# A change to a kernel

A Trainium2 kernel in raw Bass. Each change is traced through the code before it is run; then its result is given, and at the end why.

## The inputs

From the reference program:

~~~python
D_MODEL = 1024
BATCH = 1
SEQ = 512
DEPTH = 1
DEC_BATCH = 8
DEC_SEQ = 16
PAST_LEN = 512
CHUNK = 64
D_CONV = 1024
CONV_W = 3
N_RET_HEADS = 4
RET_DK = 256
RET_DV = 512
D_RET_QK = N_RET_HEADS * RET_DK
D_RET_V = N_RET_HEADS * RET_DV
D_FF = 2816
ROPE_BASE = 10000.0
LN_EPS = 1e-5
GN_EPS = 1e-6
ALPHA = (2 * DEPTH) ** 0.25
BETA = (8 * DEPTH) ** -0.25
SPLITS = (D_CONV, D_CONV, D_CONV, D_RET_QK, D_RET_QK, D_RET_V, D_RET_V, D_MODEL, D_MODEL)
D_IN = sum(SPLITS)
kernel_name = "hybrid_shortconv_retention_macaron_deepnorm_step"
_drawn_inputs = setup_inputs
def setup_inputs(seed: int = 0) -> dict:
    key = jax.random.key(seed)
    ks = jax.random.split(key, 24)
    f32 = jnp.float32
    def nrm(k, shape, scale):
        return jax.random.normal(k, shape, f32) * scale
    def gain(k):
        return 1.0 + nrm(k, (DEPTH, D_MODEL), 0.02)
    def bias(k):
        return nrm(k, (DEPTH, D_MODEL), 0.02)
    col_scale = jnp.concatenate([
        jnp.full((n,), BETA if i in (2, 5) else 1.0, f32) for i, n in enumerate(SPLITS)])
    return {
        "x_prompt": nrm(ks[0], (BATCH, SEQ, D_MODEL), 1.0),
        "x_sample": nrm(ks[1], (DEC_BATCH, DEC_SEQ, D_MODEL), 1.0),
        "cache_conv": nrm(ks[2], (DEPTH, DEC_BATCH, CONV_W - 1, D_CONV), 1.0),
        "state_ret": nrm(ks[3], (DEPTH, DEC_BATCH, N_RET_HEADS, RET_DK, RET_DV), 1.0),
        "ln1_g": gain(ks[4]),
        "ln1_b": bias(ks[5]),
        "ffn1_w_up": nrm(ks[6], (DEPTH, D_MODEL, 2 * D_FF), D_MODEL ** -0.5),
        "ffn1_w_down": nrm(ks[7], (DEPTH, D_FF, D_MODEL), BETA * D_FF ** -0.5),
        "w_in": nrm(ks[8], (DEPTH, D_MODEL, D_IN), D_MODEL ** -0.5) * col_scale,
        "conv_w": nrm(ks[9], (DEPTH, CONV_W, D_CONV), CONV_W ** -0.5),
        "w_conv_br": nrm(ks[10], (DEPTH, D_CONV, D_MODEL), BETA * D_CONV ** -0.5),
        "w_ret_br": nrm(ks[11], (DEPTH, D_RET_V, D_MODEL), BETA * D_RET_V ** -0.5),
        "w_out": nrm(ks[12], (DEPTH, D_MODEL, D_MODEL), BETA * D_MODEL ** -0.5),
        "ln2_g": gain(ks[13]),
        "ln2_b": bias(ks[14]),
        "ffn2_w_up": nrm(ks[15], (DEPTH, D_MODEL, 2 * D_FF), D_MODEL ** -0.5),
        "ffn2_w_down": nrm(ks[16], (DEPTH, D_FF, D_MODEL), BETA * D_FF ** -0.5),
        "ln3_g": gain(ks[17]),
        "ln3_b": bias(ks[18]),
    }
def setup_inputs(seed=0):
    import zlib
    import numpy as np
    out = dict(_drawn_inputs(seed))
    spreads = {}
    factors = {'ln2_g': 2.717, 'ln2_b': 2.836, 'ln3_g': 2.875, 'ln3_b': 2.903}
    for name, (base, spread) in spreads.items():
        noise = np.random.default_rng([zlib.crc32(name.encode()), seed]).standard_normal(out[name].shape)
        drawn = base * np.exp(spread * noise) if base else spread * noise
        out[name] = __import__('jax').numpy.asarray(drawn.astype(out[name].dtype))
    for name, factor in factors.items():
        out[name] = (out[name] * factor).astype(out[name].dtype)
    return out
~~~

## The kernel

This version passes the check below. Parts that the changes do not touch are left out, as marked.

~~~python
from contextlib import ExitStack
import concourse.bass as bass
import numpy as np
from concourse import mybir
D = 1024
NP, NS_, TS = 512, 8, 16
NT = NP + NS_ * TS
TT = NT // 128
PT = NP // 128
HALF = NT // 2
KT = D // 128
D_FF = 2816
# ... lines 13 to 15 left out
H, DK, DV = 4, 256, 512
PAST_LEN = 512
ALPHA = 2.0 ** 0.25
LN_EPS, GN_EPS = 1e-5, 1e-6
ROPE_BASE = 10000.0
EARLY = 3
# ... lines 22 to 31 left out
NQRAW = 2
# ... lines 33 to 71 left out
    def add(self, k=1):
# ... lines 73 to 116 left out
EARLY_PIECES = [(t, q) for t in range(EARLY) for q in range(2)]
LATE_PIECES = [(t, q) for q in range(2) for t in range(EARLY, TT)]
def transposed_bank(b, t, q):
    return b if t < EARLY else (b + 5 + LATE_PIECES.index((t, q))) % 8
def bank_roles(b):
    return (0, 6, 7) if b == 6 else (b, (b + 1) % 8, (b + 2) % 8)
def build_layer(nc, a):
# ... lines 124 to 126 left out
    with ctx:
        def sb(name, shape, dt=f32):
            return ctx.enter_context(nc.sbuf_tensor(name, shape, dt))
        def sem(name):
            return ctx.enter_context(nc.semaphore(name))
        z = sb("z", [128, TT, D])
        xh_at = (nc.sbuf_base + 31) // 32 * 32
# ... lines 134 to 136 left out
        assert xl_at == xh_at + 4 * KT * NT
        raw_at = (nc.sbuf_base + 31) // 32 * 32
        raw = sb("raw", [128, NSPL, D])
        wl = nc.alloc_sbuf_tensor_at("wl", [128, NSPL, D], f32r, offset=raw_at)
        wh = sb("wh", [128, NSPL, D], f32r)
        ident = sb("ident", [128, 128])
        mv = sb("mv", [128, TT + 1, 2])
        stats = sb("stats", [128, TT + 1, 12])
        rt = sb("rt", [128, 4, TT + 1])
# ... lines 146 to 153 left out
        class Region:
            def __init__(self, at=slab):
                self.at = at
            def take(self, name, shape, dt=f32):
                at = self.at
                self.at += -(-4 * int(np.prod(shape[1:])) // 32) * 32
                assert self.at <= end, (name, self.at, end)
                return nc.alloc_sbuf_tensor_at(name, shape, dt, offset=at)
            def level_with(self, other_at):
                self.at += (other_at - self.at) % LEVEL
        fm = Region()
        lng, lnb = fm.take("lng", [128, D]), fm.take("lnb", [128, D])
        after_ln = fm.at
        fz = Region(slab)
# ... lines 168 to 179 stand in the diff
        xin = Region(h_at).take("xin", [128, KT, NT])
        ct = [nc.alloc_sbuf_tensor_at(f"ct{n}", [128, 4, NT], f32, offset=at + 4 * HALF)
              for n, at in enumerate((xh_at, xl_at))]
        def quad_tile(n):
            return ct[n][:, :, 0:HALF]
        pm = Region(h_at)
# ... lines 186 to 189 left out
        hm = Region()
# ... lines 191 to 196 left out
        om = Region(og_at)
        ogh, ogl = om.take("ogh", [128, 4, NT], f32r), om.take("ogl", [128, 4, NT], f32r)
        qx = hm.take("qx", [128, 2, 144])
        gate_r = Region(xh_at).take("gate_r", [128, KT, NT])
        mix = Region(xl_at).take("mix", [128, KT, NT])
        vh_at = hm.at
        vh, vl = hm.take("vh", [128, PT, DV], f32r), hm.take("vl", [128, PT, DV], f32r)
        vs = hm.take("vs", [128, DV])
        on5 = Region(hm.at).take("on5", [128, DV])
        kd = hm.take("kd", [128, 2, DK])
        knh, knl = hm.take("knh", [128, PT, DK], f32r), hm.take("knl", [128, PT, DK], f32r)
# ... lines 208 to 211 left out
        ogt = Region(hm.at).take("ogt", [128, 1280])
        sc = hm.take("sc", [128, 1424])
        rot = Region(rot_at).take("rot", [128, 2, NT])
        on = Region(hm.at).take("on", [128, 5, DV])
        qkr = Region(hm.at)
        q_raw, k_raw = qkr.take("q_raw", [128, 2, NT]), qkr.take("k_raw", [128, 2, NT])
        hm.level_with(vh_at)
        sch, scl = hm.take("sch", [128, 1280], f32r), hm.take("scl", [128, 1280], f32r)
        rope = Region(hm.at).take("rope", [128, 2, NT])
        sk = Region(hm.at)
        k4 = [sk.take(n, [128, DK], f32r) for n in ("k4h", "k4l")]
        sv = Region(hm.at + 2 * 4 * NT)
        v4 = [sv.take(n, [128, DV], f32r) for n in ("v4h", "v4l")]
# ... lines 225 to 230 stand in the diff
        raw_loaded = [sem(f"raw_loaded{i}") for i in range(NSPL)]
        hi_loaded = [sem(f"hi_loaded{i}") for i in range(NSPL)]
        chunk_split = sem("chunk_split")
        raw_half, hi_half, low_half = ([sem(f"{name}_half{n}") for n in range(len(SPLIT))]
                                       for name in ("raw", "hi", "low"))
        halves = slice(0, D // 2), slice(D // 2, D)
# ... lines 237 to 246 left out
        psum_full, psum_free = sem("psum_full"), sem("psum_free")
        x_in = [sem(f"x_in{n}") for n in range(len(X_PIECES))]
        consts_in, z_in, ln_in, table_in, rope_in, cache_in = (
            sem(n) for n in ("consts_in", "z_in", "ln_in", "table_in", "rope_in", "cache_in"))
# ... lines 251 to 265 left out
        z_ready = sem("z_ready")
        root_asked = sem("root_asked")
        head_ready = sem("head_ready")
        packed = sem("packed")
        keys_masked = sem("keys_masked")
        conv_ready = sem("conv_ready")
# ... lines 272 to 277 stand in the diff
            return of[:, k * w:(k + 1) * w]
        def quad_source(n, what):
            if what in (S12, S3, S4):
                return qs[:, 0:2, :] if what == S12 else qs[:, 2 if what == S3 else 3, :]
            r = qraw[:, 2 * (n % NQRAW) + (what != A11), :]
            return r[:, 512:1024] if what == A22 else r[:, 0:512]
        def quad_slot(of, what):
            at = SLOT[what]
            return of[:, at:at + 2, :] if what == S12 else of[:, at, :]
        def by_tile(v):
            return v.rearrange("p m (h c) -> p (m h) c", h=2)
        def tiles_of(v):
# ... lines 290 to 295 stand in the diff
            return v.rearrange("p (a b) -> p a b", a=2)
        def one(v):
            return v.rearrange("p o k -> p (o k)")
        def gated_parts(n):
            dp, pt = (n // 2, n % 2) if n < 4 else (n - 4, None)
            dvs = slice(2 * dp, 2 * dp + 2)
# ... lines 302 to 314 left out
        def _(sync):
            ck, qk = Count(), Count()
            def load(n):
                for _ in range(n):
# ... lines 319 to 321 left out
                    if c in SPLIT:
                        sync.dma_start(raw[:, c % NSPL, halves[0]], a["weights"][c][:, halves[0]]
                                       ).then_inc(raw_half[SPLIT.index(c)], 16)
                        sync.dma_start(raw[:, c % NSPL, halves[1]], a["weights"][c][:, halves[1]]
# ... lines 326 to 339 left out
            def load_x(n):
                half, ks = X_PIECES[n]
                c, f = slice(half * HALF, (half + 1) * HALF), slice(ks[0], ks[-1] + 1)
# ... lines 343 to 366 left out
            def spill(q):
# ... lines 368 to 370 left out
                if is_gate(q):
                    sync.wait_ge(gate_made, gates_made(q))
                    at = 2 * int(what[2])
                    dst = a["gate_c" if what[1] == "c" else "gate_r"][:, at:at + 2, :]
                else:
                    sync.wait_ge(psum_free, PROJ_BANKS + 3 * (q + 1))
                    dst = a["qk"][j, "qk".index(what)]
                sync.dma_start(dst, tiles_of(ctp[q % 2])).then_inc(spilled[q % 2], 16)
            def projections():
                load(3)
                for t0, t1 in ((0, EARLY), (EARLY, TT)):
                    sync.wait_ge(z_ready, t1)
# ... lines 383 to 408 left out
            sync.wait_ge(psum_full, HEADS_BANKS + (H - 1) * HEAD_BANKS + U_T)
            for n in range(KT // 2):
                ms = slice(2 * n, 2 * n + 2)
                sync.dma_start(gate_r[:, ms, :], a["gate_r"][:, ms, :]).then_inc(gate_r_in[n], 16)
                sync.dma_start(mix[:, ms, :], a["mix"][:, ms, :]).then_inc(mix_in[n], 16)
                if n in (0, 2):
# ... lines 415 to 420 stand in the diff
            ck, hk, qk = Count(FIRST_HI), Count(FIRST_HI), Count()
            def high(n):
                while hk.at < min(n, CHUNKS):
                    c = hk.at
                    if c >= NSPL:
                        pool.wait_ge(chunk_used, c - NSPL + 1)
                    if c in SPLIT:
                        pool.dma_start(wh[:, c % NSPL, halves[0]], a["weights"][c][:, halves[0]]
                                       ).then_inc(hi_half[SPLIT.index(c)], 16)
                        pool.dma_start(wh[:, c % NSPL, halves[1]], a["weights"][c][:, halves[1]]
# ... lines 431 to 434 left out
            def low():
# ... lines 436 to 438 left out
                part = slice(0, D)
                if c in SPLIT:
                    n, part = SPLIT.index(c), halves[1]
                    pool.wait_ge(raw_half[n], 16)
                    pool.wait_ge(hi_half[n], 16)
                    pool.tensor_tensor(wl[:, r, halves[0]], raw[:, r, halves[0]], wh[:, r, halves[0]].bitcast(f32),
# ... lines 445 to 450 left out
            def sums(stage):
# ... lines 452 to 454 left out
                c0, c1 = 2 * (n % NQRAW), 2 * (n % NQRAW) + 1
                for c in (c0, c1):
# ... lines 457 to 459 left out
                pool.tensor_tensor(qs[:, 0, :], qraw[:, c0, 512:1024], qraw[:, c1, 512:1024],
# ... lines 461 to 463 left out
                pool.tensor_tensor(qs[:, 2, :], qraw[:, c0, 0:512], qraw[:, c0, 512:1024],
                                   ALU.add).then_inc(pool_sums, 1)
                qk.add()
            def ffn(k):
                if k == 1:
                    high(ck(3))
                    pool.wait_ge(z_ready, TT + EARLY)
# ... lines 471 to 488 left out
            def projections():
                sums(1)
                high(ck(3))
                pool.wait_ge(z_ready, EARLY)
# ... lines 493 to 501 left out
                    sums(1)
            ffn(0)
            projections()
            for _ in range(KT - 1 + H * HEAD_CHUNKS + KT - 1):
                high(ck(2))
# ... lines 507 to 512 stand in the diff
            owed = [False]
            def mm(out, lhs, rhs, start, stop, adds=False):
                ins = nc.tensor.matmul(out, lhs, rhs, start=start, stop=stop, skip_group_check=adds)
                if owed[0]:
                    owed[0] = False
# ... lines 518 to 537 left out
            def idle_products(n, b):
                for _ in range(n):
                    mm(ps[:, b, 0:HALF], ones[:, 0:128], ones[:, :], True, True)
            def unit(w_of, x_hi, x_lo, kts, x_wait=None):
                b = bank(2)
                for half in range(2):
                    c = slice(half * HALF, (half + 1) * HALF)
                    for k in range(kts):
                        if x_wait:
                            x_wait(half, k)
                        last = mm3(ps[:, b + half, 0:HALF], w_of(k), (x_hi[:, k, c], x_lo[:, k, c]),
                                   k == 0, k == kts - 1)
                    last.then_inc(psum_full, 1)
            def by_halves(own, w_ofs, x, kts, before_half, chunk_each=False, before_unit=None,
                          before_k=None):
                for half in range(2):
                    before_half(half)
                    c = slice(half * HALF, (half + 1) * HALF)
                    for u, w_of in enumerate(w_ofs):
                        if before_unit:
                            before_unit(half, u)
                        for k in range(kts):
                            if before_k:
                                before_k(half, u, k)
                            last = mm3(ps[:, (own + 2 * u) % 8 + half, 0:HALF], w_of(k),
# ... lines 563 to 566 left out
            def unit_of_halves():
# ... lines 568 to 574 left out
                unit(lambda k: (cols(k, 128, wh[:, s, :]), cols(k, 128, wl[:, s, :])), xh, xl, KT, half_wait)
                owed[0] = True
            def unit_of_chunk(x_hi=xh, x_lo=xl, x_wait=None):
                s = chunk()
                unit(lambda k: (cols(k, 128, wh[:, s, :]), cols(k, 128, wl[:, s, :])), x_hi, x_lo, KT, x_wait)
                owed[0] = True
            def natural(n_chunks, l_hi, l_lo, before=None, ends_stage=False, led=None):
                b0 = bk.at - LEAD if led is not None else bk.at
                def product(s, k, t):
                    if k == 0:
                        bank()
                    tok, kk = slice(t * 128, (t + 1) * 128), k % 2
                    last = mm3(ps[:, (b0 + t) % 8, :], (l_hi[:, k, tok], l_lo[:, k, tok]),
                               (cols(kk, 512, wh[:, s, :]), cols(kk, 512, wl[:, s, :])),
# ... lines 589 to 591 left out
                for c in range(n_chunks - 3 * ends_stage):
                    leads = led is not None and c == 0
# ... lines 594 to 600 left out
                if ends_stage:
                    slots = []
                    for tiles in (range(EARLY), range(EARLY, TT)):
                        for n in range(3):
                            c = n_chunks - 3 + n
                            if tiles[0] == 0:
                                slots.append(chunk())
                                before(2 * c + 1)
                            for t in tiles:
                                for kk in range(2):
                                    product(slots[n], 2 * c + kk, t)
                            owed[0] = tiles[0] > 0
            def last_down(led, h0):
                b0 = bk.at - LEAD
                def product(s, half, k, t):
                    at = (t + 3 * half) if t < EARLY else 2 * EARLY + 2 * half + (t - EARLY)
                    if k == 0 and (half or t >= LEAD):
                        pe.wait_ge(psum_free, b0 + at - 7)
                    tok, kk = slice(t * 128, (t + 1) * 128), k % 2
                    last = mm3(ps[:, (b0 + at) % 8, :], (hh[:, k, tok], hl[:, k, tok]),
                               (cols(kk, 512, wh[:, s, :]), cols(kk, 512, wl[:, s, :])), k == 0, k == 3)
# ... lines 622 to 720 left out
            def ffn(first):
# ... lines 722 to 732 left out
                for g, tiles in enumerate(GROUPS):
# ... lines 734 to 741 left out
                    elif g < len(GROUPS) - 1:
                        for half in range(2):
                            natural(tiles // 2, hh, hl, lambda k: pe.wait_ge(h_ready, h0 + k + 1),
# ... lines 745 to 748 left out
            def to_T(pieces):
                kept = zr.at // TT * 2 * TT
                for t, q in pieces:
# ... lines 752 to 754 left out
                    if q == 0:
                        zr.add()
                        pe.wait_ge(z_ready, zr())
# ... lines 758 to 771 left out
            def first_units():
# ... lines 773 to 778 left out
                def late_tiles():
                    bk.at = own - 2 * (TT - EARLY)
                    pe.wait_ge(x_kept, kept + 2 * EARLY)
                    to_T(LATE_PIECES)
                    bk.add(2 * FIRST_UNITS)
                def before_unit(half, u):
                    if half == 0:
                        slots.append(chunk())
                    if half == 1:
                        pe.wait_ge(x_kept, kept + 2 * EARLY + u + 1)
# ... lines 789 to 792 left out
                def before_k(half, u, k):
                    if half == 0 and (u, k) == LATE_AT:
                        late_tiles()
                    if u == 0 and k % 4 == 0:
                        pe.wait_ge(x_low, kept + ((2 * EARLY - 1, 2 * EARLY), (2 * EARLY + TT - EARLY, 2 * TT))[half][k // 4])
# ... lines 798 to 919 left out
        def _(act):
            bk, root, ad, sn, hi, kept = (Count() for _ in range(6))
            roles, merged = {}, {}
            def result(ins):
                ad.add()
                ins.then_inc(act_done, 1)
            def copy(out, in_, **kw):
                return nc.scalar.activation(out, in_, ACT.Copy, **kw)
            def full(n=1):
                b = bk.at % 8
                bk.add(n)
                act.wait_ge(psum_full, bk())
                return b
            def ln_load(k):
                act.dma_start(lng[:, :], a[f"ln{k}_g"].to_broadcast([128, D])).then_inc(ln_in, 16)
                act.dma_start(lnb[:, :], a[f"ln{k}_b"].to_broadcast([128, D])).then_inc(ln_in, 16)
# ... lines 936 to 946 left out
            def chain_copy(n, product, out, **kw):
                act.wait_ge(chain_full, chained(n, product))
                copy(out, ps[:, roles[n][0], 0:HALF], **kw).then_inc(chain_copied, 1)
# ... lines 950 to 954 left out
            def x_hi_parts(stage):
                for j, t in enumerate((0, 2, 1, 3)):
                    act.wait_ge(t_summed, 4 * stage + j + 1)
                    copy(th[:, t, :], t32[:, t, :]).then_inc(t_hi, 1)
            def window(ffn):
                x_hi_parts(2 * ffn)
                if ffn == 0:
                    first_hi_part(3)
                    act.dma_start(z[:, 0:PT, :], a["x_prompt"].rearrange("(t p) d -> p t d", p=128)).then_inc(z_in, 16)
                    act.dma_start(z[:, PT, :], a["x_sample"]).then_inc(z_in, 16)
# ... lines 965 to 1038 left out
            def roots(c0, c1):
                root.add()
                act.wait_ge(root_asked, root())
                result(nc.scalar.activation(rt[:, 1, c0:c1], rt[:, 0, c0:c1], ACT.Sqrt))
            def roots_and_to_T():
                roots(0, EARLY)
                to_T(EARLY_PIECES)
                roots(EARLY, TT)
                to_T(LATE_PIECES)
            def to_T(pieces):
                copied = []
                for t, q in pieces:
                    b = transposed_bank(full(), t, q)
                    part = slice(4 * q, 4 * q + 4), slice(t * 128, (t + 1) * 128)
                    x = four(ps[:, b, :])
                    result(copy(xh[:, part[0], part[1]], x))
# ... lines 1055 to 1059 left out
            for n in range(1, len(X_PIECES), 2):
                half, ks = X_PIECES[n]
                c, f = slice(half * HALF, (half + 1) * HALF), slice(ks[0], ks[-1] + 1)
                act.dma_start(xin[:, f, c], a["x_T"][:, f, c]).then_inc(x_in[n], 16)
            def first_hi_part(c, part=slice(0, D)):
                act.wait_ge(raw_loaded[c % NSPL], 16 * (c // NSPL + 1))
                copy(wh[:, c % NSPL, part], raw[:, c % NSPL, part]).then_inc(first_hi, 1)
            for n, (half, ks) in enumerate(X_PIECES):
                c, f = slice(half * HALF, (half + 1) * HALF), slice(ks[0], ks[-1] + 1)
                act.wait_ge(x_in[n], 16)
                result(copy(xh[:, f, c], xin[:, f, c]))
                if n == 0:
                    first_hi_part(0, slice(0, D // 2))
                    first_hi_part(0, slice(D // 2, D))
# ... lines 1074 to 1091 left out
            def unit_gate(out):
                b = full(2)
# ... lines 1094 to 1135 left out
            def masked_keys(group):
                for bb in range(4):
                    st = 4 * group + bb
                    copy(km[:, bb, :], kp[:, st // 2, :].bitcast(f32),
                         scale=odd_even[:, st % 2:st % 2 + 1]).then_inc(keys_masked, 1)
            def state_store(i, group, slots, use):
                for n, slot in enumerate(slots):
                    act.wait_ge(psum_free, bk(use + 2 * n + 2 - bk.at))
                    act.dma_start(dram_state("ret_sample", group, slot, i),
                                  state[:, slot, :].rearrange("p (k e) -> p k e", k=2)
                                  ).then_inc(state_out[slot], 16)
            def head(i):
                u0 = bk.at
# ... lines 1149 to 1154 stand in the diff
                bk.add(U_V)
                for t in range(TT):
                    b = full()
                    result(copy(vh[:, t, :] if t < PT else v4[0][:, :], ps[:, b, :]))
                result(copy(vs[:, :], ps[:, b, :]))
                act.wait_ge(table_in, i * 16 + 16)
                for t in range(TT):
                    b = full()
                    if t >= 2:
                        act.wait_ge(psum_free, bk(-2))
                    result(copy(kd[:, t % 2, :], ps[:, b, 0:DK], scale=ht[:, HT_K + t:HT_K + t + 1]))
# ... lines 1166 to 1171 left out
                def gate(u):
                    b = full(2)
                    result(nc.scalar.activation(two(sg[:, u, :]), pair(b), ACT.Sigmoid))
                gate(0)
                gate(1)
                full()
# ... lines 1178 to 1183 left out
                for half in range(2):
                    act.wait_ge(psum_full, bk(1 + half))
                    result(nc.scalar.activation(cols(half, HALF, sg[:, 3, :]), ps[:, bk.at % 8 + half, 0:HALF],
# ... lines 1187 to 1189 left out
                for n in range(6):
                    act.wait_ge(psum_free, bk(1))
                    hi, _, tmp, _ = gated_parts(n)
                    result(copy(hi, tmp))
# ... lines 1194 to 1215 left out
                    merge_hi([4 + t])
            act.wait_ge(psum_free, bk())
            ln_load(2)
            act.wait_ge(sp_out, 16 * H)
            bk.add(2 * TT)
            roots_and_to_T()
# ... lines 1222 to 1234 stand in the diff
                act.wait_ge(state_out[slot], 32 * H)
        @block.vector
        def _(dve):
            bk, ad, st, hr, zr, root, lo = (Count() for _ in range(7))
            V = nc.vector
            def step(ins):
                st.add()
                ins.then_inc(dve_step, 1)
            def after():
                dve.wait_ge(dve_step, st())
            def full(n=1):
                b = bk.at % 8
                bk.add(n)
                dve.wait_ge(psum_full, bk())
                return b
            def act_result(n=1):
                ad.add(n)
                dve.wait_ge(act_done, ad())
            def tt(out, x, y, op):
                return V.tensor_tensor(out, x, y, op)
            def split(hi, lo, x):
                step(V.tensor_copy(hi, x))
# ... lines 1257 to 1274 left out
            def x_sums(stage):
# ... lines 1276 to 1278 left out
                n1, n2, t3, t4 = (four(t32[:, j, :]) for j in range(4))
# ... lines 1280 to 1283 left out
                V.scalar_tensor_tensor(out=n2, in0=n1, scalar=-1.0, in1=b22, op0=ALU.mult,
                                       op1=ALU.subtract).then_inc(t_summed, 1)
                dve.wait_ge(t_summed, t0 + 3)
                V.scalar_tensor_tensor(out=t4, in0=n2, scalar=-1.0, in1=b21, op0=ALU.mult,
                                       op1=ALU.subtract).then_inc(t_summed, 1)
            def x_lo_parts(stage, js=range(4)):
                dve.wait_ge(t_summed, 4 * stage + 4)
                for j, t in list(enumerate((0, 2, 1, 3)))[js[0]:js[-1] + 1]:
                    dve.wait_ge(t_hi, 4 * stage + j + 1)
                    tt(tl[:, t, :], t32[:, t, :], th[:, t, :].bitcast(f32), ALU.subtract).then_inc(t_ready, 1)
            def plain_tile(u):
                act_result()
                b = full(2)
                s = two(sig[:, :])
                tt(s, pair(b), s, ALU.mult).then_inc(psum_free, 2)
                dve.wait_ge(psum_free, bk())
                b = full(2)
                tt(two(h32[:, :]), pair(b), s, ALU.mult).then_inc(psum_free, 2)
                dve.wait_ge(psum_free, bk())
                V.memset(mv[:, TT, 0:1], 0.0).then_inc(plain_summed, 1)
                act_result()
# ... lines 1305 to 1316 left out
            def conv_prompt(j, m):
# ... lines 1318 to 1320 left out
                step(V.tensor_scalar(y[:, 0:NP], u[:, 0:NP], conv_weight(2, c), None, ALU.mult))
                for n in (1, 0):
                    late = 2 - n
                    after()
                    step(V.scalar_tensor_tensor(out=y[:, late:NP], in0=u[:, 0:NP - late], scalar=conv_weight(n, c),
                                                in1=y[:, late:NP], op0=ALU.mult, op1=ALU.add))
            def conv_sample(j):
# ... lines 1328 to 1331 left out
                for u, y, old, c in parts:
                    step(V.tensor_scalar(y, u, conv_weight(2, c), None, ALU.mult))
                for n in (1, 0):
                    late = 2 - n
                    after()
                    for u, y, old, c in parts:
                        step(V.scalar_tensor_tensor(out=y[:, :, late:TS], in0=u[:, :, 0:TS - late],
                                                    scalar=conv_weight(n, c), in1=y[:, :, late:TS],
                                                    op0=ALU.mult, op1=ALU.add))
                for n in (1, 0):
                    after()
                    for u, y, old, c in parts:
                        step(V.scalar_tensor_tensor(out=y[:, :, 0:2 - n], in0=old[:, :, n:2], scalar=conv_weight(n, c),
# ... lines 1345 to 1349 left out
            def after_projection(q):
# ... lines 1351 to 1359 left out
                if what == "cb":
                    after()
                    dve.wait_ge(gates_saved, 32)
                    tt(yr[:, 2 * j:2 * j + 2, :], tiles_of(c), tiles_of(cy),
                       ALU.mult).then_inc(conv_made, 1)
            def quad(n):
# ... lines 1366 to 1373 left out
                elif m % 2:
                    dve.wait_ge(sig_made, m // 2 + 1)
                    step(tt(quad_tile(0), quad_tile(0), quad_tile(1), ALU.mult))
# ... lines 1377 to 1389 left out
                tt(c[:, 3, :], pu[:, n % 2, 2, :], ps[:, w, 0:HALF], ALU.subtract).then_inc(c22_made, 1)
# ... lines 1391 to 1397 left out
                full(banks_of(n))
                dve.wait_ge(chain_copied, chained(n, P4))
                tt(c[:, 0:2, :], pu[:, n % 2, 0:2, :], ps[:, y:y + 2, 0:HALF], ALU.add).then_inc(psum_free, banks_of(n))
                if not projects and m % 2:
                    dve.wait_ge(psum_free, bk())
                    tt(quad_tile(1), quad_tile(0), quad_tile(1), ALU.mult).then_inc(h_summed, 1)
# ... lines 1404 to 1410 left out
            def banks_freed(n):
                bk.add(n)
                V.memset(mv[:, TT, 0:1], 0.0).then_inc(psum_free, n)
            def projections():
# ... lines 1415 to 1438 left out
                for m in range(KT):
                    if m % 2 == 0:
                        dve.wait_ge(gate_c_in[m // 2], 16)
                    b = full(2)
                    tt(two(yr[:, m, :]), pair(b), two(yr[:, m, :]), ALU.mult).then_inc(psum_free, 2)
            def ffn(k):
# ... lines 1445 to 1456 left out
                down(0.5 / ALPHA, 0, range(2))
                quad_lo_part(n, A11)
                quad_lo_part(n, S12)
                down(0.5 / ALPHA, 0, range(2, TT))
                quad_lo_part(n, A12)
                quad_lo_part(n, S3)
                down(0.5 / ALPHA, 1, range(TT - 2))
                quad_lo_part(n, A22)
                quad_lo_part(n, S4)
                down(0.5 / ALPHA, 1, range(TT - 2, TT))
                second_sum(n + 1)
                fourth_sum(n + 1)
                for g in range(1, len(GROUPS)):
# ... lines 1470 to 1472 left out
                    if g < len(GROUPS) - 1:
                        down(0.5 / ALPHA, 0)
                        down(0.5 / ALPHA, 1)
            def down(scale, half, tiles=range(TT), residual=z):
                for t in tiles:
                    b = full()
                    zt = cols(half, 512, z[:, t, :])
# ... lines 1480 to 1489 stand in the diff
                step(tt(t, inv, inv, ALU.mult))
                after()
                step(tt(t, t, rt[:, 0, c0:c1], ALU.mult))
                after()
                step(V.tensor_scalar(t, t, -0.5, 1.5, ALU.mult, ALU.add))
                after()
                step(tt(inv, inv, t, ALU.mult))
                after()
            def moments(half, tiles):
                for t in tiles:
                    step(V.bn_stats(stats[:, t, 6 * half:6 * half + 6], cols(half, 512, z[:, t, :])))
            def inv_deviation(tiles):
                after()
                for t in tiles:
                    step(V.bn_aggr(mv[:, t, :], stats[:, t, :]))
                after()
                inv_root(tiles[0], tiles[-1] + 1, LN_EPS / ALPHA ** 2)
            def scale_and_shift(tiles):
                for t in tiles:
                    step(V.scalar_tensor_tensor(out=z[:, t, :], in0=z[:, t, :], scalar=mv[:, t, 0:1],
                                                in1=lng[:, :], op0=ALU.subtract, op1=ALU.mult))
                    after()
                    V.scalar_tensor_tensor(out=z[:, t, :], in0=z[:, t, :], scalar=rt[:, 2, t:t + 1],
                                           in1=lnb[:, :], op0=ALU.mult, op1=ALU.add).then_inc(z_ready, 1)
            def end_stage(k, scale, transpose=True, after_ffn=True):
                early, late = range(EARLY), range(EARLY, TT)
                if not after_ffn:
                    moments(0, range(TT))
                else:
                    for t in early:
                        down(scale, 0, [t])
                        moments(0, [t])
                residual = z if after_ffn else z_kept
                for t in early:
                    down(scale, 1, [t], residual)
                    moments(1, [t])
                inv_deviation(early)
                dve.wait_ge(ln_in, 32 * k)
                scale_and_shift(early[:2])
                if after_ffn:
                    down(scale, 0, late)
                scale_and_shift(early[2:])
                if transpose:
                    bk.add(len(late))
                    to_T(EARLY_PIECES)
                    bk.add(-len(late) - 2 * EARLY)
                down(scale, 1, late, residual)
                if transpose:
                    bk.add(2 * EARLY)
                    transposed_freed(k, early)
                if after_ffn:
                    moments(0, late)
                moments(1, late)
                inv_deviation(late)
                scale_and_shift(late)
# ... lines 1545 to 1550 stand in the diff
                V.memset(mv[:, TT, 0:1], 0.0).then_inc(psum_free, 2 * len(tiles))
            def to_T(pieces):
                for t, q in pieces:
                    b = transposed_bank(full(), t, q)
                    act_result()
                    part = slice(4 * q, 4 * q + 4), slice(t * 128, (t + 1) * 128)
                    tt(xl[:, part[0], part[1]], ps[:, b, :].rearrange("p (a b) -> p a b", a=4),
                       xh[:, part[0], part[1]].bitcast(f32), ALU.subtract).then_inc(x_low, 1)
            def first_low_part(c, made, part=slice(0, D)):
# ... lines 1560 to 1562 left out
            V.memset(ones[:, :].bitcast(f32), 1.0).then_inc(ones_made, 1)
            for n, (half, ks) in enumerate(X_PIECES):
                c, f = slice(half * HALF, (half + 1) * HALF), slice(ks[0], ks[-1] + 1)
                act_result()
                tt(xl[:, f, c], xin[:, f, c], xh[:, f, c].bitcast(f32), ALU.subtract).then_inc(x_ready, 1)
                if n == 0:
                    first_low_part(0, 1, slice(0, D // 2))
                    first_low_part(0, 2, slice(D // 2, D))
# ... lines 1571 to 1573 left out
            end_stage(1, 0.5 / ALPHA)
            projections()
            step(V.memset(qx[:, :, 128:144], 0.0))
            step(V.memset(sc[:, 1408:1424], 0.0))
            step(V.memset(vp[96:128, :, :].bitcast(f32), 0.0))
            step(V.memset(kp[96:128, :, :].bitcast(f32), 0.0))
            dve.wait_ge(rope_in, 32)
            def rotate(raw_tile):
                after()
                step(tt(rope[:, 0, :], raw_tile[:, 0, :], cos[:, :], ALU.mult))
                step(tt(rope[:, 1, :], raw_tile[:, 0, :], sin[:, :], ALU.mult))
                step(tt(rot[:, 0, :], raw_tile[:, 1, :], sin[:, :], ALU.mult))
                step(tt(rot[:, 1, :], raw_tile[:, 1, :], cos[:, :], ALU.mult))
                after()
                step(tt(rot[:, 0, :], rope[:, 0, :], rot[:, 0, :], ALU.subtract))
                step(tt(rot[:, 1, :], rope[:, 1, :], rot[:, 1, :], ALU.add))
# ... lines 1590 to 1593 left out
            def normalise(b, c, out):
                V.tensor_scalar(out, ps[:, b, :], mv[:, c, 0:1], rt[:, 2, c:c + 1],
                                ALU.subtract, ALU.mult).then_inc(psum_free, 1)
            def signal_head():
                after()
                V.memset(rt[:, 3, 5:6], 0.0).then_inc(head_ready, 1)
            def gated(n):
                b = full()
                _, _, tmp, silu = gated_parts(n)
                if n < 4:
                    tt(tmp, ps[:, b, :].rearrange("p (t k r) -> p t k r", t=2, k=2), silu,
                       ALU.mult).then_inc(psum_free, 1)
                else:
                    tt(tmp.rearrange("p k (s r) -> p k s r", s=NS_),
                       ps[:, b, :].rearrange("p (k s r) -> p k s r", k=2, s=NS_)[:, :, :, 0:TS],
                       silu.rearrange("p k (s r) -> p k s r", s=NS_), ALU.mult).then_inc(psum_free, 1)
            def gated_lo(n):
                act_result()
                hi, lo, tmp, _ = gated_parts(n)
                step(tt(lo, tmp, hi.bitcast(f32), ALU.subtract))
            def head(i):
# ... lines 1615 to 1617 left out
                step(split(qh[:, :, :], ql[:, :, :], rot[:, :, :]))
                dve.wait_ge(table_in, i * 16 + 16)
                for d in range(2):
                    step(tt(qx[:, d, 0:128], rot[:, d, NP:NT], ht[:, HT_Q:HT_Q + 128], ALU.mult))
                rotate(k_raw)
                split(kh[:, :, :], kl[:, :, :], rot[:, :, :]).then_inc(head_ready, 1)
                for t in range(TT):
                    b = full()
                    act_result(1 if t < PT else 2)
                    hi, lo = (vh[:, t, :], vl[:, t, :]) if t < PT else (v4[0][:, :], v4[1][:, :])
                    tt(lo, ps[:, b, :], hi.bitcast(f32), ALU.subtract).then_inc(psum_free, 1)
                for t in range(TT):
                    full()
                    act_result()
                    hi, lo = (knh[:, t, :], knl[:, t, :]) if t < PT else (k4[0][:, :], k4[1][:, :])
                    split(hi, lo, kd[:, t % 2, :]).then_inc(psum_free, 1)
                for j in range(3):
                    b = full()
                    n = NP - 128 * j
                    tt(sc[:, SC0[j]:SC0[j] + n], ps[:, b, 0:n], ht[:, HT_S:HT_S + n],
                       ALU.mult).then_inc(psum_free, 1)
                b = full()
                step(tt(sc[:, SC0[3]:SC0[3] + 128], ps[:, b, 128:256], ht[:, HT_S:HT_S + 128], ALU.mult))
                tt(sc[:, SC0[4]:SC0[4] + 128], ps[:, b, 384:512], ht[:, HT_M:HT_M + 128],
                   ALU.mult).then_inc(psum_free, 1)
# ... lines 1643 to 1645 left out
                def gate(u):
                    act_result()
                    b = full(2)
                    tt(two(sg[:, u, :]), pair(b), two(sg[:, u, :]), ALU.mult).then_inc(psum_free, 2)
# ... lines 1650 to 1652 left out
                for c in range(5):
                    banks.append(full())
                    step(V.bn_stats(stats[:, c, 0:6], ps[:, banks[c], :]))
                after()
                V.memset(rt[:, 3, 0:1], 0.0)
                for c in range(5):
                    step(V.bn_aggr(mv[:, c, :], stats[:, c, 0:6]))
                after()
                inv_root(0, 5, GN_EPS)
# ... lines 1662 to 1664 left out
                b = full()
                step(V.bn_stats(stats[:, 5, 0:6], ps[:, b, :]))
                after()
                V.memset(rt[:, 3, 5:6], 0.0)
                step(V.bn_aggr(mv[:, 5, :], stats[:, 5, 0:6]))
                after()
                inv_root(5, 6, GN_EPS)
                normalise(b, 5, on5[:, :])
                def new_state(slots, loads):
                    for slot in slots:
                        dve.wait_ge(state_in[slot], i * 48 + 16 * loads)
                        for d in range(2):
                            b = full()
                            s = cols(d, DV, state[:, slot, :])
                            V.scalar_tensor_tensor(out=s, in0=s, scalar=ht[:, HT_G:HT_G + 1], in1=ps[:, b, :],
                                                   op0=ALU.mult, op1=ALU.add).then_inc(psum_free, 1)
                new_state((0, 1), 2)
                for half in range(2):
                    act_result()
                    s, b = cols(half, HALF, sg[:, 3, :]), full()
                    tt(s, ps[:, b, 0:HALF], s, ALU.mult).then_inc(psum_free, 1)
# ... lines 1686 to 1704 left out
                for d in range(2):
                    b = full()
                    V.tensor_copy(sp[:, d, :], ps[:, b, :]).then_inc(psum_free, 1)
                def branch(m):
                    b = full(2)
                    if i:
                        ins = tt(two(yr[:, m, :]), pair(b), two(yr[:, m, :]), ALU.add)
                    else:
                        ins = V.tensor_copy(two(yr[:, m, :]), pair(b))
                    ins.then_inc(psum_free, 2)
                    added[m] = bk()
                def merge(m):
# ... lines 1717 to 1720 left out
                    step(tt(yr[:, m, :], yr[:, m, :], gate_r[:, m, :], ALU.mult))
# ... lines 1722 to 1754 left out
                merge_lo(KT - 1)
            for i in range(H):
                head(i)
            for t in range(TT):
                dve.wait_ge(z_kept_in[t], 16)
# ... lines 1760 to 1766 stand in the diff
    k = np.arange(128)
    t = np.zeros((H, 128, HT_W), f)
    scale = f(DK ** -0.5)
    for h in range(H):
        diff = np.arange(NP)[None, :] - k[:, None]
        t[h, :, HT_S:HT_S + NP] = np.where(diff >= 0, np.exp(lg[h] * np.maximum(diff, 0).astype(f)), 0) * scale
        diff = k[None, :] - k[:, None]
        inside = (diff >= 0) & (k[None, :] // TS == k[:, None] // TS)
        t[h, :, HT_M:HT_M + 128] = np.where(inside, np.exp(lg[h] * np.maximum(diff, 0).astype(f)), 0) * scale
        t[h, :, HT_Q:HT_Q + 128] = np.exp(lg[h] * (k % TS + 1).astype(f))[None, :]
        for tile in range(PT):
            t[h, :, HT_K + tile] = np.exp(lg[h] * (NP - 1 - (tile * 128 + k)).astype(f)) * scale
        t[h, :, HT_K + PT] = np.exp(lg[h] * (TS - 1 - k % TS).astype(f)) * scale
# ... lines 1780 to 1783 left out
    half = DK // 2
# ... lines 1785 to 1788 left out
IN_AT = dict(zip(("cb", "cc", "ch", "q", "k", "v", "g", "gc", "gr"),
                 (int(c) for c in np.cumsum([0, D, D, D, H * DK, H * DK, H * DV, H * DV, D]))))
def quad_chunks(ffn1_up, w_in, ffn2_up):
# ... lines 1792 to 1794 left out
    for w, cs in ((ffn1_up, ffn_columns), (w_in, columns), (ffn2_up, ffn_columns)):
        for c in cs:
            for rows in (slice(0, D // 2), slice(D // 2, D)):
                blocks = [w[rows, c + m * 128:c + (m + 1) * 128].reshape(4, 128, 128) for m in range(2)]
                out.append(np.stack(blocks).transpose(2, 0, 1, 3).reshape(128, D))
    return np.stack(out)
def weight_chunks(ffn1_up, ffn1_down, w_in, w_conv, w_ret, w_out, ffn2_up, ffn2_down):
    out = []
    def tiled(w, cols):
        return w.reshape(-1, 128, cols).transpose(1, 0, 2).reshape(128, -1)
# ... lines 1805 to 1809 left out
    def ffn(up, down):
        f0 = 0
        for tiles in GROUPS:
# ... lines 1813 to 1815 left out
            if f0 + tiles < FT:
                for half in range(2):
                    natural(down, half * 512, f0, f0 + tiles)
# ... lines 1819 to 1822 left out
            f0 += tiles
# ... lines 1824 to 1835 left out
    for half in range(2):
# ... lines 1837 to 1839 left out
def kernel(x_prompt, x_sample, cache_conv, state_ret, ln1_g, ln1_b, ffn1_w_up, ffn1_w_down, w_in, conv_w,
           w_conv_br, w_ret_br, w_out, ln2_g, ln2_b, ffn2_w_up, ffn2_w_down, ln3_g, ln3_b):
# ... lines 1842 to 1845 left out
    xp, xs = arr(x_prompt)[0], arr(x_sample).reshape(NS_ * TS, D)
    x = np.concatenate([xp, xs])
    cos, sin = rope_tables()
    ins = {
# ... lines 1850 to 1859 left out
        "ln3_g": arr(ln3_g), "ln3_b": arr(ln3_b),
# ... lines 1861 to 1865 left out
    outs = {
        "y_prompt": (NP, D), "y_sample": (NS_ * TS, D), "conv_state": (128, KT, NS_ + 1, 2),
# ... lines 1868 to 1874 left out
    args["z_scratch"] = nc.dram_tensor("z_scratch", (128, TT, D), mybir.dt.float32, kind="Internal").ap()
# ... lines 1876 to 1884 left out
~~~

## The check

Each version is built for the chip and then run in the instruction-level simulator with its race detector on. The run must end, and the outputs must be finite and agree with the reference within bounds. A version can fail by a data race, a semaphore race, a deadlock, NaN or inf, wrong values, a read of memory that it has not written, or a refusal by the build. The simulator fills memory that was never written with NaN and refuses most reads of bytes that still belong to an earlier tile. The race detector takes semaphore waits and drains, with what follows from them, as order. Queue order serves between TensorE's matmuls and transposes, except in the row-tile case below; on another engine it does not order a compute instruction's write after an earlier compute instruction's read, whatever the distance. It also counts as data races, when nothing orders them, two engines on one PSUM bank and 32-partition quadrant, reads included; two matmuls from different row tiles of one tiling mode into one bank and quadrant; and two Pool instructions in which different Q7 cores both read or both write the same 16 partitions, the cores being counted from each operand's start partition. A wait on an engine's compute instruction covers its earlier compute instructions. Most reads of SBUF or PSUM bytes last written under another tensor's name are refused, padding included.

## Change 1, to the kernel above

~~~diff
--- before.py
+++ after.py
@@ -168,12 +168,12 @@
         sig, h32 = fz.take("sig", [128, NT]), fz.take("h32", [128, NT])
         pu = Region(slab).take("pu", [128, 2, 3, HALF])
         qraw = fm.take("qraw", [128, 2 * NQRAW, D])
-        fm.level_with(xh_at)
         wqh, wql = fm.take("wqh", [128, 7, 512], f32r), fm.take("wql", [128, 7, 512], f32r)
         sums_at = fm.at
         th, tl = fm.take("th", [128, 4, 4 * HALF], f32r), fm.take("tl", [128, 4, 4 * HALF], f32r)
         t32 = nc.alloc_sbuf_tensor_at("t32", [128, 4, 4 * HALF], f32, offset=fm.at - 4 * 16 * HALF)
         qs = fm.take("quad_s", [128, 4, 512])
+        fm.level_with(xh_at)
         h_at = fm.at
         hh = fm.take("hh", [128, max(GROUPS), NT], f32r)
         hl = fm.take("hl", [128, max(GROUPS), NT], f32r)
@@ -225,6 +225,8 @@
         sg = hm.take("sg", [128, 4, NT])
         sp = hm.take("sp", [128, 2, DV])
         z_kept = Region(sums_at).take("z_kept", [128, TT, D])
+        y = Region(sums_at).take("y", [128, TT, D])
+        squares = t32[:, :, 0:D]
         cm = Region(sums_at)
         zh, zl = cm.take("zh", [128, KT, NT], f32r), cm.take("zl", [128, KT, NT], f32r)
         ps = ctx.enter_context(nc.psum_tensor("ps", [128, 8, 512], f32))
@@ -272,6 +274,8 @@
         state_in = [sem(f"state_in{i}") for i in range(4)]
         state_out = [sem(f"state_out{i}") for i in range(4)]
         z_saved, y_out, conv_out, sp_out = sem("z_saved"), sem("y_out"), sem("conv_out"), sem("sp_out")
+        mean_made, scaled, y_scaled, y_biased, y_added, y_done = (
+            sem(n) for n in ("mean_made", "scaled", "y_scaled", "y_biased", "y_added", "y_done"))
         ones_made = sem("ones_made")
         block = ctx.enter_context(nc.Block())
         def cols(k, w, of):
@@ -290,6 +294,8 @@
             return v[:, :, :].rearrange("p (m h) c -> p m (h c)", h=2)
         def four(v):
             return v.rearrange("p (a b) -> p a b", a=4)
+        def y_rows(t):
+            return a["y_prompt"][t * 128:(t + 1) * 128, :] if t < PT else a["y_sample"]
         def pair(b):
             return ps[:, b:b + 2, 0:HALF]
         def two(v):
@@ -415,6 +421,9 @@
                     load(1)
             load(KT)
             ffn(1)
+            for half in range(2):
+                sync.wait_ge(y_done, 2 + half)
+                sync.dma_start(cols(half, 512, y_rows(TT - 1)), cols(half, 512, y[:, TT - 1, :])).then_inc(y_out, 16)
             assert (ck.at, qk.at) == (CHUNKS, sum(QUAD_COUNT))
         @block.gpsimd
         def _(pool):
@@ -507,6 +516,10 @@
                 low()
             low()
             ffn(1)
+            pool.wait_ge(y_biased, 16)
+            for t in range(EARLY):
+                pool.wait_ge(y_scaled, t + 1)
+                pool.dma_start(y_rows(t), y[:, t, :], accum_op=ALU.add).then_inc(y_added, 16)
         @block.tensor
         def _(pe):
             ck, bk, hr, zr, hd, kc = (Count() for _ in range(6))
@@ -1149,6 +1162,9 @@
                 if i:
                     act.wait_ge(psum_free, bk())
                     table_load(i)
+                    if i == 1:
+                        act.dma_start(a["y_prompt"][0:EARLY * 128, :], a["ln3_b"].to_broadcast([EARLY * 128, D])
+                                      ).then_inc(y_biased, 16)
                     for slot in range(4):
                         act.wait_ge(state_out[slot], i * 32)
                     state_load(i, 0)
@@ -1222,13 +1238,26 @@
             act.wait_ge(z_ready, 2 * TT)
             ffn(1)
             ln_load(3)
+            def square(t):
+                act.wait_ge(mean_made, t + 1)
+                result(nc.scalar.activation(squares[:, t % 4, :], z[:, t, :], ACT.Square, bias=mv[:, t, 0:1],
+                                            accum_out=mv[:, t, 1:2]))
+            def scale(t):
+                nc.scalar.activation(y[:, t, :], y[:, t, :], ACT.Copy, scale=rt[:, 2, t:t + 1]).then_inc(y_scaled, 1)
+            for t in range(EARLY):
+                square(t)
             roots(0, EARLY)
+            act.wait_ge(scaled, 1)
+            for t in range(EARLY - 1):
+                scale(t)
+            for t in range(EARLY, TT):
+                square(t)
             roots(EARLY, TT)
-            for t in range(TT):
-                act.wait_ge(z_ready, 2 * TT + t + 1)
-                dst = a["y_prompt"][t * 128:(t + 1) * 128, :] if t < PT else a["y_sample"]
-                act.dma_start(dst, z[:, t, :]).then_inc(y_out, 16)
-            act.wait_ge(y_out, 16 * TT)
+            scale(EARLY - 1)
+            act.wait_ge(y_done, 1)
+            act.dma_start(y_rows(EARLY), y[:, EARLY, :]).then_inc(y_out, 16)
+            act.wait_ge(y_out, 16 * 3)
+            act.wait_ge(y_added, 16 * EARLY)
             act.wait_ge(conv_out, 16)
             act.wait_ge(sp_out, 16 * H)
             for slot in range(4):
@@ -1480,10 +1509,13 @@
                     V.scalar_tensor_tensor(out=zt, in0=ps[:, b, :], scalar=scale, in1=cols(half, 512, residual[:, t, :]),
                                            op0=ALU.mult, op1=ALU.add).then_inc(psum_free, 1)
                 dve.wait_ge(psum_free, bk())
-            def inv_root(c0, c1, eps):
+            def inv_root(c0, c1, eps, per=None):
                 var, r, inv, t = mv[:, c0:c1, 1], rt[:, 1, c0:c1], rt[:, 2, c0:c1], rt[:, 3, c0:c1]
                 root.add()
-                V.tensor_scalar(rt[:, 0, c0:c1], var, eps, None, ALU.add).then_inc(root_asked, 1)
+                if per is None:
+                    V.tensor_scalar(rt[:, 0, c0:c1], var, eps, None, ALU.add).then_inc(root_asked, 1)
+                else:
+                    V.tensor_scalar(rt[:, 0, c0:c1], var, per, eps, ALU.mult, ALU.add).then_inc(root_asked, 1)
                 act_result()
                 step(V.reciprocal(inv, r))
                 after()
@@ -1545,6 +1577,49 @@
                 if transpose:
                     to_T(LATE_PIECES)
                     transposed_freed(k, late)
+            def last_norm(scale):
+                early, late = range(EARLY), range(EARLY, TT)
+                def summed(half, t):
+                    b = full()
+                    zt = cols(half, 512, z[:, t, :])
+                    V.scalar_tensor_tensor(out=zt, in0=ps[:, b, :], scalar=scale, in1=zt, op0=ALU.mult, op1=ALU.add,
+                                           accum_out=stats[:, t, half:half + 1]).then_inc(psum_free, 1)
+                def mean(t):
+                    dve.wait_ge(psum_free, bk())
+                    V.tensor_scalar(mv[:, t, 0:1], stats[:, t, 0:1], stats[:, t, 1:2], -1.0 / D,
+                                    ALU.add, ALU.mult).then_inc(mean_made, 1)
+                def with_gain(t):
+                    dve.wait_ge(mean_made, t + 1)
+                    step(V.scalar_tensor_tensor(out=y[:, t, :], in0=z[:, t, :], scalar=mv[:, t, 0:1],
+                                                in1=lng[:, :], op0=ALU.add, op1=ALU.mult))
+                def inv_deviation_of(tiles):
+                    act_result(len(tiles))
+                    inv_root(tiles[0], tiles[-1] + 1, LN_EPS / ALPHA ** 2, 1.0 / D)
+                def scale_and_bias(t, halves):
+                    for c in halves:
+                        V.scalar_tensor_tensor(out=y[:, t, c], in0=y[:, t, c], scalar=rt[:, 2, t:t + 1],
+                                               in1=lnb[:, c], op0=ALU.mult, op1=ALU.add).then_inc(y_done, 1)
+                for t in early:
+                    summed(0, t)
+                dve.wait_ge(ln_in, 32 * 3)
+                for t in early:
+                    summed(1, t)
+                    mean(t)
+                    if t:
+                        with_gain(t - 1)
+                with_gain(EARLY - 1)
+                inv_deviation_of(early)
+                V.memset(rt[:, 3, TT:TT + 1], 0.0).then_inc(scaled, 1)
+                for t in late:
+                    summed(0, t)
+                for t in late:
+                    summed(1, t)
+                    mean(t)
+                for t in late:
+                    with_gain(t)
+                inv_deviation_of(late)
+                scale_and_bias(EARLY, (slice(0, D),))
+                scale_and_bias(EARLY + 1, (slice(0, 512), slice(512, D)))
             def transposed_freed(k, tiles):
                 dve.wait_ge(x_low, 2 * TT * (k - 1) + 2 * (tiles[-1] + 1))
                 dve.wait_ge(x_kept, 2 * TT * (k - 1) + 2 * (tiles[-1] + 1))
@@ -1760,7 +1835,7 @@
                 down(1.0 / ALPHA, 0, [t], z_kept)
             end_stage(2, 1.0 / ALPHA, after_ffn=False)
             ffn(1)
-            end_stage(3, 0.5 / ALPHA, transpose=False)
+            last_norm(0.5 / ALPHA)
 def decay_tables():
     f = np.float32
     lg = np.log(f(1.0) - f(2.0) ** (f(-5.0) - np.arange(H, dtype=f))).astype(f)
~~~

### Trace

1. The hunks, in order.
- Hunk 1 moves `fm.level_with(xh_at)` from before `wqh` to before `h_at`; `wqh`, `wql`, `sums_at`, `th`, `tl`, `t32`, `qs` and `h_at` may shift.
- Hunk 2 adds `y` [128, 5, 1024] at `sums_at`, and `squares = t32[:, :, 0:D]`.
- Hunk 3 adds semaphores `mean_made`, `scaled`, `y_scaled`, `y_biased`, `y_added`, `y_done`.
- Hunk 4 adds `y_rows(t)`.
- Hunk 5: SP stores the two halves of tile 4 after `y_done` 2 and 3.
- Hunk 6: Pool issues three accumulating DMAs of `y` tiles 0 to 2.
- Hunk 7: ACT broadcasts `ln3_b` into rows 0 to 383 of `y_prompt` in head 1.
- Hunk 8: ACT gains `square` and `scale`, and stores tile 3.
- Hunk 9: `inv_root` gains `per`.
- Hunks 10 and 11: `last_norm` replaces `end_stage(3, ...)`.

2. Layout. HALF = 320, so `th` and `tl` are 4 × 1280 × 4 = 20480 bytes each. `t32` sits at `fm.at - 20480`, which is over `tl`. `y` is 5 × 1024 × 4 = 20480 bytes from `sums_at`, exactly `th`. So `y` and `squares` do not overlap each other. `squares` is only written, and every `y[:, t, :]` is written under its own name by `with_gain(t)` before any read. `LEVEL` and `end` are left out, so the space total cannot be formed. Every later region that depends on the move uses `sums_at` or `h_at` by name.

3. Are the writes over `th` and `tl` ordered after TensorE's last reads of them? `square(0)` waits `mean_made >= 1`. `mean(0)` follows `summed(1, 0)`, whose `full()` waits `psum_full` for a bank of the last down product. That wait covers TensorE's earlier matmuls, given that the `th`/`tl` readers belong to the up products. Those lines are left out. `with_gain` follows the same wait.

4. PSUM bank order. The old `end_stage(3, transpose=False)` took banks as early half 0, early half 1, late half 0, late half 1. `last_norm` takes them in the same order: 3 + 3 + 2 + 2 = 10 calls of `full()`, each with `psum_free` +1. TensorE sees the same counts.

5. `act_done` counts. ACT gives results: squares 0 to 2 (3), `roots(0, 3)` (1), squares 3 and 4 (2), `roots(3, 5)` (1). DVE waits `act_result(3)`, 1 inside `inv_root`, `act_result(2)`, then 1. `scale` increments `y_scaled` only. Both sides total 7, in the same order.

6. A cycle? ACT waits `scaled >= 1`, given by the memset after the early `inv_root`, which needs only earlier ACT results. `square(3)` waits `mean_made >= 4`, which DVE gives before its `act_result(2)`. `y_done` reaches 1, 2, 3; ACT waits 1, SP waits 2 and 3. `y_out` gets 16 from ACT and 2 × 16 from SP, against a wait for 48. `y_added` gets 3 × 16 = 48. Every wait can be met.

7. `y_scaled` order: `scale(0)`, `scale(1)`, later `scale(2)` give 1, 2, 3, so Pool's `wait_ge(y_scaled, t + 1)` matches tile t. The shared `y_out` and `y_added` are waited only at their full totals, 48 each, so no partial count can satisfy them.

8. `mv`. DVE writes `mv[:, t, 0:1]`; ACT reads it after `mean_made >= t + 1` and writes `mv[:, t, 1:2]`; DVE reads that after `act_result`. `with_gain(t)` has its own `dve.wait_ge(mean_made, t + 1)`. `mean(t)` reads `stats[:, t, 0:2]` and `with_gain` reads `z` after `dve.wait_ge(psum_free, bk())`, which covers both `summed` calls. Earlier DVE reads of `stats` and `mv` in `end_stage(2)` ended in `after()` and `z_ready` waits, before `ffn(1)`.

9. ACT's in-place `scale(t)` reads `y` and `rt[:, 2, t]`. The memset carrying `scaled` comes after `inv_root`'s final `after()`, and a wait on a compute instruction covers the engine's earlier compute instructions, `with_gain(0..2)` included. The memset writes `rt[:, 3, 5:6]`, outside the columns 0:3 and 3:5 that `inv_root` uses. The late `inv_root` writes `rt[:, 0, 3:5]`, `rt[:, 2, 3:5]` and `rt[:, 3, 3:5]`, apart from column 2 that `scale(2)` reads. `scale_and_bias` reads `y[:, 3]`, `y[:, 4]` after the `after()` calls that cover the `with_gain` steps. `lnb` is covered by `ln_in >= 96`.

10. Reuse of `squares`: `t % 4` sends tile 4 to slot 0, written by `square(0)` on ACT. Is this write ordered after that one? `square(4)` waits `mean_made >= 5`. `mean(4)` is issued after `inv_deviation_of(early)`, whose `act_result(3)` waited for `square(0)`. The chain of waits orders them.

11. DRAM. The Trainium skill, "DMA: Bandwidth & Descriptors", states that accumulation is allowed only from the GpSimd queue, and that an accumulating DMA must wait for an earlier access of the same bytes. Pool issues it, after `pool.wait_ge(y_biased, 16)`. The three accumulates name rows 0:128, 128:256, 256:384, which are disjoint, and tile 3 (rows 384:512) is a plain store. The broadcast repeats the source only, which that page permits; it writes 384 distinct rows, so no accumulate meets unwritten memory. `y_rows(4)` is `y_sample`, [128, 1024], and `cols` slices its columns as it does those of `y[:, 4, :]`.

12. Values. `summed` uses `op1=ALU.add` with `accum_out`, giving half-row sums if the accumulator adds. `mean` forms (s0 + s1) × (−1/1024), the negative mean, with one pointer pair in `in0` and scalar 1. `Square` with that bias gives (z − mean)²; the Trainium skill, "ScalarE activation tables: per-element evaluation and per-set limits", says the accumulator output adds the results along the free dim. `per = 1/D` makes the variance, with the same `LN_EPS / ALPHA ** 2`. `with_gain` gives (z − mean) × g; early tiles get × inv on ACT and the bias from DRAM; late tiles get × inv + `lnb`. Whether each `accum_out` instruction starts from zero, the Trainium skill does not say.

13. Operands. `summed` has one PSUM tensor input. All operands start at partition 0. `scale` uses `Copy` with a pointer scale and no bias, a [128, 1] fp32 SBUF operand. `squares[:, s, :]` is [128, 1024], matching `z[:, t, :]`. Accumulator outputs are fp32.

14. Removed lines: ACT's waits on `z_ready` above 2·TT went with the increments of `scale_and_shift`. TensorE's `to_T` was not called for stage 3, which had `transpose=False`. No printed line still waits on those counts.

15. Weighing. No printed line leads to a fault. What stays open is the space after the moved `level_with`, TensorE's readers of `th` and `tl`, and the accumulator's starting value, none of them decided by the printed code. The riskiest new access is the accumulate onto `y_prompt`, closed by `pool.wait_ge(y_biased, 16)` and `pool.wait_ge(y_scaled, t + 1)`. The version is expected to pass.

Verdict before the run: it passes the check (chance of passing: 70 in 100).

### Result

The version passed the check. It also gave the right result on a Trainium2 chip.

## Why change 1 passed

A near version failed with a semaphore race:

~~~text
SemaphoreRace: Activation (I-16593) increments semaphore 202:y_out from 48 to 64 and is not ordered after Pool (I-20248)'s wait for it >= 48, which can be met by Pool (I-1674) (incremented it to 16), Pool (I-1676) (incremented it to 32), Pool (I-1678) (incremented it to 48) and also by Pool (I-1676) (incremented it to 32), Pool (I-1678) (incremented it to 48) and this update: on hardware the wait may pass after either.
~~~

From that version to this one:

~~~diff
--- before.py
+++ after.py
@@ -275,6 +275,6 @@
         state_out = [sem(f"state_out{i}") for i in range(4)]
         z_saved, y_out, conv_out, sp_out = sem("z_saved"), sem("y_out"), sem("conv_out"), sem("sp_out")
-        mean_made, scaled, y_scaled, y_biased, y_done = (
-            sem(n) for n in ("mean_made", "scaled", "y_scaled", "y_biased", "y_done"))
+        mean_made, scaled, y_scaled, y_biased, y_added, y_done = (
+            sem(n) for n in ("mean_made", "scaled", "y_scaled", "y_biased", "y_added", "y_done"))
         ones_made = sem("ones_made")
         block = ctx.enter_context(nc.Block())
@@ -520,5 +520,5 @@
             for t in range(EARLY):
                 pool.wait_ge(y_scaled, t + 1)
-                pool.dma_start(y_rows(t), y[:, t, :], accum_op=ALU.add).then_inc(y_out, 16)
+                pool.dma_start(y_rows(t), y[:, t, :], accum_op=ALU.add).then_inc(y_added, 16)
         @block.tensor
         def _(pe):
@@ -1257,5 +1257,6 @@
             act.wait_ge(y_done, 1)
             act.dma_start(y_rows(EARLY), y[:, EARLY, :]).then_inc(y_out, 16)
-            act.wait_ge(y_out, 16 * (TT + 1))
+            act.wait_ge(y_out, 16 * 3)
+            act.wait_ge(y_added, 16 * EARLY)
             act.wait_ge(conv_out, 16)
             act.wait_ge(sp_out, 16 * H)
~~~

The weakest place was the completion counting of the final stores, which come from three queues: Pool accumulates tiles 0 to 2, ACT stores tile 3, and SP stores the two halves of tile 4.

In the near version all six DMAs incremented `y_out`, and the printed wait was `16 * (TT + 1)` = 96. The message names a Pool wait for `y_out >= 48`, instruction I-20248. No line printed above writes such a wait. Pool's three accumulates, I-1674, I-1676 and I-1678, reach 48. ACT's store I-16593 is ordered neither after that wait nor after all three of those increments, so two accumulates plus the ACT store reach 48 as well.

The rule comes from the message: a wait that different sets of increments can meet is a race. The Trainium skill, "DMA: Bandwidth & Descriptors", agrees: when DMAs in flight share a semaphore, a partial count does not show which one has landed.

The passing version separates the counts. `.then_inc(y_added, 16)` leaves only Pool's three DMAs on `y_added`, where 3 × 16 = 48 is the full total. `y_out` keeps ACT's one store and SP's two, and `act.wait_ge(y_out, 16 * 3)` waits for all of them.

The trace in hindsight. Step 7 decided it: `y_out` and `y_added` are each waited at their full total of 48. That step counted only the printed waits and did not foresee a Pool wait like I-20248, which the separate `y_added` makes harmless. The same reasoning applied to the near version's printed wait of 96 would have missed its race.

Steps 2 and 3 rested on left-out lines: `LEVEL`, `end`, and TensorE's readers of `th` and `tl`. The result settles the space after the moved `level_with`. The right values, on the chip too, settle the doubt of step 12 about the starting value of these `accum_out` instructions.

To carry over. When final stores are split over the Pool, ACT and SP queues, check that Pool's DMAs have a semaphore of their own, so that a wait at Pool's subtotal cannot be met by another queue's increment. Check also that each semaphore's written wait is its full total, or that each increment it does not count is ordered after the wait or after the increments it counts.
